# A change to a kernel

A Trainium2 kernel in Tile. Each change is traced through the code before it is run; then its result is given, and at the end why.

## The inputs

From the reference program:

~~~python
D_MODEL = 1024
BATCH = 1
SEQ = 256
DEPTH = 2
N_MIXERS = 4
HEADS_PER_GROUP = 4
GROUP_WIDTH = D_MODEL // N_MIXERS
HD = GROUP_WIDTH // HEADS_PER_GROUP
MIX_WIDTH = N_MIXERS * GROUP_WIDTH
NSA_HEADS = HEADS_PER_GROUP
NSA_CMP_LEN = 32
NSA_CMP_STRIDE = 16
NSA_CMP_HIDDEN = 4 * HD
NSA_SEL_LEN = 64
NSA_TOPK = 16
NSA_WINDOW = 512
DIFF_HEADS = HEADS_PER_GROUP
DIFF_QK_DIM = HD // 2
DIFF_V_DIM = HD
GLA_HEADS = HEADS_PER_GROUP
GLA_DK = HD // 2
GLA_DV = HD
GLA_GATE_RANK = 16
GLA_TAU = 16.0
HG_HEADS = HEADS_PER_GROUP
HG_DK = HD
HG_DV = HD
CHUNK = 64
Q_BLOCK = 128
D_FF = 7 * D_MODEL // 2
N_EXPERTS = 8
TOP_K = 2
D_FF_EXPERT = 7 * D_MODEL // 2
PLE_DIM = 256
EPS = 1e-6
NEG = -1e30
BIG = 1e30
IN_COLS = sum(IN_SPLITS)
kernel_name = 'hybrid_nsa_diff_gla_hgrn2_moe_block'
~~~

The reference program's inputs, by name, type and shape:

~~~text
x: float32 [1, 256, 1024]
p: float32 [2, 1, 256, 256]
norm_attn: float32 [2, 1024]
w_in: float32 [2, 1024, 3228]
w_out: float32 [2, 1024, 1024]
nsa_cmp_pos: float32 [2, 2, 32, 64]
nsa_cmp_w1: float32 [2, 2, 2048, 256]
nsa_cmp_w2: float32 [2, 2, 256, 64]
nsa_qk_gain: float32 [2, 4, 64]
diff_qk_gain: float32 [2, 2, 32]
diff_lambda: float32 [2, 4, 32]
diff_norm: float32 [2, 64]
gla_w_gate2: float32 [2, 16, 128]
gla_b_gate: float32 [2, 128]
gla_norm: float32 [2, 64]
hgrn_lb_logits: float32 [2, 256]
hgrn_norm: float32 [2, 64]
norm_ffn: float32 [2, 1024]
ffn_w_gate: float32 [1, 1024, 3584]
ffn_w_up: float32 [1, 1024, 3584]
ffn_w_down: float32 [1, 3584, 1024]
moe_router: float32 [1, 1024, 8]
moe_w_gate: float32 [1, 8, 1024, 3584]
moe_w_up: float32 [1, 8, 1024, 3584]
moe_w_down: float32 [1, 8, 3584, 1024]
ple_norm: float32 [2, 1024]
ple_w_gate: float32 [2, 1024, 1024]
ple_w_proj: float32 [2, 256, 1024]
~~~

## The kernel

This version passes the check below. Parts that the changes do not touch are left out, as marked.

~~~python
# ... lines 1 to 5 stand in the diff
from concourse import mybir
from concourse._compat import with_exitstack
F32 = mybir.dt.float32
F32R = mybir.dt.float32r
BF16 = mybir.dt.bfloat16
U8 = mybir.dt.uint8
I32 = mybir.dt.int32
# ... lines 13 to 15 left out
AX = mybir.AxisListType
P = 128
D = 1024
NK = D // P
DEPTH = 2
EPS = 1e-6
NEG = -1e30
N_EXP = 8
NB = 7
RAW = 2048
PAR = {}
_o = 0
for _n, _w in (("lam", 128), ("dn", 64), ("gn", 64), ("rn", 64), ("lb", 512), ("cg", 6), ("pos", 32),
               ("w2", 256), ("wg2", 128), ("router", 64)):
    PAR[_n] = slice(_o, _o + _w)
    _o += _w
# ... lines 32 to 65 stand in the diff
    def act_copy(o, i, scale=1.0):
        S.activation(o, i, AF.Copy, scale=scale)
# ... lines 68 to 76 stand in the diff
                plan.extend((A["ffn_gu"][2 * f2], A["ffn_gu"][2 * f2 + 1], A["ffn_dn"][f2]))
        else:
            gu = [(e, b) for e in range(N_EXP) for b in range(NB)]
            for n, (e, b) in enumerate(gu):
                plan.extend(A["moe_gu"][e, b, t] for t in range(4))
                if n:
                    e1, b1 = gu[n - 1]
                    plan.extend(A["moe_dn"][e1, 2 * b1 + t] for t in range(2))
            plan.extend(A["moe_dn"][N_EXP - 1, 2 * (NB - 1) + t] for t in range(2))
# ... lines 86 to 91 left out
    def load_next():
        if at[0] < len(plan):
            src = plan[at[0]]
# ... lines 95 to 99 left out
    def pop():
        while at[0] < min(at[1] + BUFS["raw"] - 1, len(plan)) or at[0] <= at[1]:
            load_next()
        at[1] += 1
        return ring.pop(0)
    def split(x, o_hi, o_lo):
        act_copy(o_hi, x)
        V.tensor_tensor(o_lo, x, f(o_hi), op=ALU.subtract)
    def pop_split():
        r = pop()
        n = r.shape[1]
        hi, lo = T("hi", [P, RAW], F32R)[:, :n], T("lo", [P, RAW], F32R)[:, :n]
        split(r, hi, lo)
        return hi, lo
    def mm3(o, lh, ll, rh, rl, start, stop):
        PE.matmul(o, lh, rh, start=start, stop=False)
        PE.matmul(o, lh, rl, start=False, stop=False)
        PE.matmul(o, ll, rh, start=False, stop=stop)
    def mm(o, l, r, start=True, stop=True):
        PE.matmul(o, l, r, start=start, stop=stop, skip_group_check=True)
    h = sb.tile([P, 2, D], F32, name="h")
    for t in range(2):
        nc.sync.dma_start(h[:, t, :], A["x"][t])
    cf = sb.tile([P, NCF], F32, name="cf")
    nc.sync.dma_start(cf, A["const_f"])
    one = sb.tile([P, 1], F32, name="one")
    V.memset(one, 1.0)
# ... lines 127 to 133 stand in the diff
        V.tensor_scalar(r[:n], ss[:n], EPS, None, op0=ALU.add)
# ... lines 135 to 141 stand in the diff
    def norm(g, cn):
        xh, xl = T("x", [P, NK, 256], F32R), T("x", [P, NK, 256], F32R)
        for t in range(2):
            ss = T("sm", [P, 1])
            S.activation(cn[:, t, :], h[:, t, :], AF.Square, scale=1.0 / 32.0, accum_out=ss)
            rs = rstd(ss, P, 1)
            V.scalar_tensor_tensor(cn[:, t, :], h[:, t, :], rs, g, op0=ALU.mult, op1=ALU.mult)
            transposed(cn, t, xh, xl)
        return xh, xl
    def transposed(x, t, xh, xl):
        for q in range(2):
            pt = PS("c", [P, 4, P])
            for c in range(4):
                transpose(pt[:, c, :], x[:, t, (4 * q + c) * P:(4 * q + c + 1) * P])
# ... lines 156 to 170 stand in the diff
                k = k0 + kk
                mm3(acc[t], xh[:, k, t * P:(t + 1) * P], xl[:, k, t * P:(t + 1) * P],
                    wh[:, kk, n0:n0 + n], wl[:, kk, n0:n0 + n], first and kk == 0, last and kk == nk - 1)
    def full_product(xh, xl):
        acc = [PS("w", [P, 2, 512]) for _ in range(2)]
        for q in range(4):
            wh, wl = pop_split()
            wh = wh.rearrange("p (k n) -> p k n", k=2)
            wl = wl.rearrange("p (k n) -> p k n", k=2)
            order = [(t, kk, n) for t in range(2) for kk in range(2) for n in range(2)]
            for t, kk, n in order:
                k = 2 * q + kk
                mm3(acc[t][:, n, :], xh[:, k, t * P:(t + 1) * P], xl[:, k, t * P:(t + 1) * P],
# ... lines 184 to 190 stand in the diff
        if i == 0:
            late_consts()
# ... lines 193 to 199 stand in the diff
            acc = PS("w", [P, 2, 512])
            for q in range(2):
                wh, wl = pop_split()
                wh = wh.rearrange("p (k n) -> p k n", k=4)
                wl = wl.rearrange("p (k n) -> p k n", k=4)
                tokens_x_w([acc[:, t, :424] for t in range(2)], xh, xl, 4 * q, 4, wh, wl, 0, 424,
                           q == 0, q == 1)
            if g4 == 0:
                act_copy(uA, acc[:, :, :284])
# ... lines 209 to 214 left out
        v_slc, v_win, d_v, g_v, r_i = 0, 64, 128, 384, 640
# ... lines 216 to 235 left out
        S.activation(e1, e1, AF.Exp, scale=-1.0)
        S.activation(e1, e1, AF.Ln, bias=one)
        ls = T("S4", [P, 2, 396])
        V.tensor_scalar(ls, z, 0.0, None, op0=ALU.min)
        V.tensor_tensor(ls, ls, e1, op=ALU.subtract)
        V.tensor_tensor(z[:, :, :256], ls[:, :, :256], z[:, :, :256], op=ALU.subtract)
        kp = T("S2", [P, 2, 256])
# ... lines 243 to 257 left out
        lh, ll = T("S4", [P, 2, 396], F32R), T("S4", [P, 2, 396], F32R)
        split(ls, lh, ll)
        def c_pair():
            wh, wl = pop_split()
            wh = wh.rearrange("p (k n) -> p k n", k=NK)
            wl = wl.rearrange("p (k n) -> p k n", k=NK)
            o = PS("c", [P, 2, 256])
            for c in range(2):
                for k in range(NK):
# ... lines 267 to 323 stand in the diff
        Xc = T("S4", [P, 2, 16, 32])
        G.memset(Xc, 0.0)
        for j in range(2):
            for s in range(2):
                rows = slice(64 * s, 64 * s + 64)
                srcv = bass.AP(tensor=pd.tensor, offset=pd[rows, j, s:s + 1].offset,
                               ap=[pd[rows].ap[0], (2, 16), (16, 15)])
                pos = par[rows, PAR["pos"]][:, j * 16:(j + 1) * 16].unsqueeze(2).to_broadcast([64, 16, 15])
                V.tensor_tensor(Xc[rows, j, :, :15], srcv, pos, op=ALU.add)
# ... lines 333 to 356 left out
        V.tensor_tensor(vbd, pcv[:, 1, :].unsqueeze(1).to_broadcast([P, 4, 64]),
                        cb[:, CB["bd"]].rearrange("p (h d) -> p h d", d=64), op=ALU.mult)
        kc2 = T("S1", [P, 2, 64])
        ssk = T("sm", [P, 1])
        S.activation(kc2[:32, 0, :], pcv[:32, 0, :], AF.Square, scale=0.125, accum_out=ssk[:32])
        rsk = rstd(ssk, 32, 1)
        V.tensor_scalar(kc2[:32], pcv[:32, 0, :].unsqueeze(1).to_broadcast([32, 2, 64]), rsk[:32], None,
                        op0=ALU.mult)
        pkc = PS("c", [P, 32])
# ... lines 366 to 454 stand in the diff
            S.activation(s2, po, AF.Square, scale=0.125)
            ss = T("sm", [P, 4])
            V.tensor_reduce(ss, s2, axis=AX.X, op=ALU.add)
            rs = rstd(ss, P, 4)
            V.tensor_tensor(osl, po, rs.unsqueeze(2).to_broadcast([P, 4, 64]), op=ALU.mult)
            if m == 1:
                V.tensor_tensor(osl, osl, ngain.unsqueeze(1).to_broadcast([P, 4, 64]), op=ALU.mult)
# ... lines 462 to 494 stand in the diff
                for a in range(4):
                    transpose(pt[:, a, :], p[:, a, kb * P:(kb + 1) * P])
                s = T("S2", [P, 4, P])
                if kb == 0:
                    act_copy(s, pt)
# ... lines 500 to 520 stand in the diff
            pt = PS("c", [P, P])
            transpose(pt, p.rearrange("p a b -> p (a b)"))
            pT = T("S1", [P, P])
            V.tensor_copy(pT, pt)
            po = PS("c", [P, 4, 64])
# ... lines 526 to 539 stand in the diff
        le = T("sm", [P, 2])
        V.tensor_reduce(le, lt, axis=AX.X, op=ALU.add)
        S.activation(le, le, AF.Exp)
# ... lines 543 to 563 stand in the diff
        mh, ml = T("x", [P, NK, 256], F32R), T("x", [P, NK, 256], F32R)
        for t in range(2):
            transposed(mix, t, mh, ml)
        acc = full_product(mh, ml)
        for t in range(2):
# ... lines 569 to 574 stand in the diff
        if i == 0:
            ffn(xh, xl)
        else:
            moe(cn, xh, xl, par)
        if tap:
            tap(i, "h2", h)
        pT = T("S2", [P, 2, 256])
        nc.scalar.dma_start(pT, A["p"][i])
        pTh, pTl = T("S2", [P, 2, 256], F32R), T("S2", [P, 2, 256], F32R)
        split(pT, pTh, pTl)
        wh, wl = pop_split()
        wh = wh.rearrange("p (k n) -> p k n", k=2)
        wl = wl.rearrange("p (k n) -> p k n", k=2)
# ... lines 588 to 597 left out
        g_attn = gain_row("norm_attn", i + 1) if i + 1 < DEPTH else None
        acc = full_product(xh, xl)
# ... lines 600 to 609 left out
    def lower_bound(par):
        l0, l1 = par[:, PAR["lb"]][:, :256], par[:, PAR["lb"]][:, 256:]
        m = T("S1", [P, 256])
        V.tensor_tensor(m, l0, l1, op=ALU.max)
        pq = T("S2", [P, 2, 256])
# ... lines 615 to 619 left out
        V.tensor_tensor(pq, pq, m.unsqueeze(1).to_broadcast([P, 2, 256]), op=ALU.mult)
# ... lines 621 to 624 left out
    def ffn(xh, xl):
        acc = [PS("w", [P, 2, 512]) for _ in range(2)]
        pend = []
        def down(f0):
            wh, wl = pop_split()
            wh = wh.rearrange("p (k n) -> p k n", k=2)
            wl = wl.rearrange("p (k n) -> p k n", k=2)
# ... lines 632 to 659 left out
    def moe(cn, xh, xl, par):
        rh, rl = T("sm2", [P, 64], F32R), T("sm2", [P, 64], F32R)
        split(par[:, PAR["router"]], rh, rl)
        pl = PS("c", [P, 2, 8])
# ... lines 664 to 669 left out
        mx = sb.tile([P, 2, 8], F32, name="mx")
# ... lines 671 to 676 left out
        iota8 = cf[:, CF["iota8"]]
# ... lines 678 to 696 left out
        tri, ones = cb[:, CB["tri"]], cb[:, CB["ones"]]
# ... lines 698 to 707 left out
        V.tensor_scalar(over, most, float(P), None, op0=ALU.is_gt)
        ch, cl = T("x", [P, 2, D], F32R), T("x", [P, 2, D], F32R)
        for t in range(2):
            split(cn[:, t, :], ch[:, t, :], cl[:, t, :])
        iota = cf[:, CF["iota"]]
        if stop != "noover":
            spill(ch, cl, pos, comb, over)
        sel, xg = {}, {}
        def gather(pr):
            s = T("S2", [P, 2, 2, P], F32R)
            for t in range(2):
# ... lines 719 to 725 stand in the diff
                    cc = slice((2 * c2 + c) * P, (2 * c2 + c + 1) * P)
# ... lines 727 to 735 stand in the diff
                st = T("S1", [P, 2, P], F32R)
                act_copy(st, o)
# ... lines 738 to 744 stand in the diff
                    wh, wl = pop_split()
                    wh = wh.rearrange("p (k n) -> p k n", k=4)
# ... lines 747 to 753 stand in the diff
            V.tensor_tensor(s, s, o[:, 1, :], op=ALU.mult)
            hid[e, b] = s
        def down(e, b):
            s = hid.pop((e, b))
            pt = PS("c", [P, 4, P])
            for c in range(4):
                transpose(pt[:, c, :], s[:, c * P:(c + 1) * P])
            hh, hl = T("S2", [P, 4, P], F32R), T("S2", [P, 4, P], F32R)
            split(pt, hh, hl)
            if b == 0:
                acc[e] = [PS("c", [P, 512]) for _ in range(2)]
            for q in range(2):
                wh, wl = pop_split()
                wh = wh.rearrange("p (k n) -> p k n", k=2)
                wl = wl.rearrange("p (k n) -> p k n", k=2)
                for kk in range(2):
                    c = 2 * q + kk
                    for n in range(2):
                        mm3(acc[e][n], hh[:, c, :], hl[:, c, :], wh[:, kk, n * 512:(n + 1) * 512],
                            wl[:, kk, n * 512:(n + 1) * 512], b == 0 and c == 0, b == NB - 1 and c == 3)
# ... lines 774 to 788 stand in the diff
        for e in range(N_EXP):
            for b in range(NB):
                if e == 0 and b == 0:
                    gather(0)
                if b == 5 and e % 2 == 1 and e + 1 < N_EXP:
                    gather(e // 2 + 1)
                gate_up(e, b)
                if last is not None:
# ... lines 797 to 799 left out
    def spill(ch, cl, pos, comb, over):
        iota = cf[:, CF["iota"]]
        rv = nc.values_load(over[0:1, 0:1], min_val=0, max_val=1)
        with tc.If(rv > 0):
            pd = dr.tile([N_EXP, P, 4], F32, name="slots")
            pk = sb.tile([P, N_EXP, 4], F32, name="pk")
# ... lines 806 to 809 left out
            with tc.For_i(0, N_EXP, 1) as e:
                pc = T("sm", [P, 1, 4])
                nc.sync.dma_start(pc, pd[bass.ds(e, 1)].rearrange("e p c -> p e c"))
                pc = pc[:, 0, :]
# ... lines 814 to 816 left out
                xg = T("S4", [P, NK, P])
# ... lines 818 to 825 left out
                po = PS("c", [P, 2, P])
# ... lines 827 to 830 left out
                acc = [PS("c", [P, 512]) for _ in range(2)]
# ... lines 832 to 859 left out
                for n in range(2):
                    act_copy(y[:, n * 512:(n + 1) * 512], acc[n])
                for t in range(2):
                    for n in range(2):
                        o = PS("c", [P, 512])
                        mm(o, sT[:, t, :], y[:, n * 512:(n + 1) * 512])
                        hs = h[:, t, n * 512:(n + 1) * 512]
                        V.scalar_tensor_tensor(hs, o, pc[:, 2 + t:3 + t], hs, op0=ALU.mult, op1=ALU.add)
    g = g_next
    for i in range(DEPTH):
# ... lines 870 to 890 stand in the diff
    for g in range(4):
        for n in range(15):
            sel[32 * g + n, 32 * (g // 2) + n] = 1.0
    cf[:, CF["sel"]] = sel
    dup = np.zeros((P, 2, P), np.float32)
    for j in range(2):
        dup[64 * j + r % 64, j, r] = 1.0
    cf[:, CF["dup"]] = dup.reshape(P, -1)
    cf[:, CF["valid"]] = (r >= 31)[:, None]
    cf[:, CF["iota"]] = r[None]
    cf[:, CF["iota8"]] = np.arange(8)[None]
    import ml_dtypes
# ... lines 903 to 921 stand in the diff
            g = tok + i
            mid = g // B * B + B // 2
            lo, up = (mid, g) if g >= mid else (g + 1, mid - 1)
            for s in range(max(lo - tok, 0), min(up - tok, P - 1) + 1):
# ... lines 926 to 932 stand in the diff
            ple_w_gate, ple_w_proj):
    L = DEPTH
    c = np.ascontiguousarray
    o = {"x": c(x.reshape(2, P, D)), "norm_attn": c(norm_attn), "norm_ffn": c(norm_ffn), "ple_norm": c(ple_norm)}
    o["p"] = c(p.reshape(L, 256, 2, P).transpose(0, 3, 2, 1))
    wt = np.zeros((L, D, 1696), w_in.dtype)
# ... lines 939 to 945 left out
    def pairs(w):
# ... lines 947 to 960 left out
    par = np.zeros((L, P, NPAR), x.dtype)
# ... lines 962 to 966 left out
    cg = np.zeros((L, P, 6), x.dtype)
    qg = nsa_qk_gain
# ... lines 969 to 997 left out
~~~

## The check

Each version is built for the chip and then run in the instruction-level simulator with its race detector on. The run must end, and the outputs must be finite and agree with the reference within bounds. A version can fail by a data race, a semaphore race, a deadlock, NaN or inf, wrong values, a read of memory that it has not written, or a refusal by the build. The simulator fills memory that was never written with NaN and refuses most reads of bytes that still belong to an earlier tile. Tile gives a tile its slot at its first write; tiles of one tag take their slots in the order in which the code first writes them, while other ready work may be reordered; a deadlock over slots is found when the kernel is built. The race detector takes semaphore waits and drains, with what follows from them, as order. Queue order serves between TensorE's matmuls and transposes, except in the row-tile case below; on another engine it does not order a compute instruction's write after an earlier compute instruction's read, whatever the distance. It also counts as data races, when nothing orders them, two engines on one PSUM bank and 32-partition quadrant, reads included; two matmuls from different row tiles of one tiling mode into one bank and quadrant; and two Pool instructions in which different Q7 cores both read or both write the same 16 partitions, the cores being counted from each operand's start partition. A wait on an engine's compute instruction covers its earlier compute instructions. Most reads of SBUF or PSUM bytes last written under another tensor's name are refused, padding included.

## Change 1, to the kernel above

~~~diff
--- before.py
+++ after.py
@@ -1,5 +1,5 @@
 import math
-from contextlib import ExitStack
+from contextlib import ExitStack, contextmanager
 import numpy as np
 import concourse.bass as bass
 import concourse.tile as tile
@@ -32,34 +32,50 @@
 NPAR = _o
 CF = {}
 _o = 0
-for _n, _w in (("ident", 128), ("esel", 7 * 22), ("rsel", 7 * 128), ("sel", 64), ("dup", 256),
-               ("valid", 2), ("iota", 128), ("iota8", 8)):
+for _n, _w in (("ident", 128), ("esel", 3 * 10), ("rsel", 3 * 128), ("sel", 64), ("dup", 256), ("hm2", 2),
+               ("hm4", 4), ("hm2m", 2), ("hm4m", 4), ("hm4s", 4), ("valid", 2), ("iota", 128), ("iota8", 8)):
     CF[_n] = slice(_o, _o + _w)
     _o += _w
 NCF = _o
 CB = {}
 _o = 0
-for _n, _w in (("ident", 128), ("causal", 128), ("cmp", 256), ("tri", 128), ("ones", 128), ("bd", 256)):
+for _n, _w in (("ident", 128), ("causal", 128), ("cmp", 64), ("tri", 128), ("ones", 128), ("bd", 256)):
     CB[_n] = slice(_o, _o + _w)
     _o += _w
 NCB = _o
 LEVELS = (256, 128, 64, 32, 16, 8, 4, 2)
-MASKED = ((128, 64, 32), (16,), (8,), (4,), (2,))
 @with_exitstack
 def decoder_trunk(ctx: ExitStack, tc: tile.TileContext, A, out, stop=None, tap=None):
     nc = tc.nc
     sb = ctx.enter_context(tc.tile_pool(name="sb", bufs=1))
     ps = ctx.enter_context(tc.tile_pool(name="ps", bufs=1, space=bass.MemoryType.PSUM))
     dr = ctx.enter_context(tc.tile_pool(name="dr", bufs=1, space=bass.MemoryType.DRAM))
-    BUFS = {"raw": 5, "hi": 2, "lo": 2, "x": 2, "S8": 5, "S4": 5, "S2": 8, "S1": 10, "sm": 24, "sm2": 4,
-            "par": 1, "u2": 1, "w": 2, "c": 4}
-    cnt = [0]
+    BUFS = {"raw": 6, "hi": 2, "lo": 2, "x": 2, "g": 1, "par": 1, "sm": 24, "sm2": 4, "w": 2, "c": 4}
+    MIXER = {"S8": 3, "S4": 8, "S2": 7, "S1": 10}
+    FFN = {"hi+": 1, "lo+": 1, "S8": 2, "S4": 6, "S2": 8, "S1": 6}
+    count = [0]
+    turn = {}
+    phase = {}
+    @contextmanager
+    def phase_pool(name, bufs):
+        with tc.tile_pool(name=name, bufs=1, reuse_waits="tile") as pool:
+            phase.update(pool=pool, bufs=bufs)
+            yield
+            phase.clear()
     def T(tag, shape, dt=F32):
-        cnt[0] += 1
-        return sb.tile(shape, dt, name=f"{tag}_{cnt[0]}", tag=tag, bufs=BUFS[tag])
+        count[0] += 1
+        name = f"{tag}_{count[0]}"
+        if phase and tag + "+" in phase["bufs"]:
+            n = BUFS[tag] + phase["bufs"][tag + "+"]
+            turn[tag] = (turn.get(tag, -1) + 1) % n
+            if turn[tag] >= BUFS[tag]:
+                return phase["pool"].tile(shape, dt, name=name, tag=tag + "+", bufs=n - BUFS[tag])
+        if tag in BUFS:
+            return sb.tile(shape, dt, name=name, tag=tag, bufs=BUFS[tag])
+        return phase["pool"].tile(shape, dt, name=name, tag=tag, bufs=phase["bufs"][tag])
     def PS(tag, shape, dt=F32):
-        cnt[0] += 1
-        return ps.tile(shape, dt, name=f"p{tag}_{cnt[0]}", tag="p" + tag, bufs=BUFS[tag])
+        count[0] += 1
+        return ps.tile(shape, dt, name=f"p{tag}_{count[0]}", tag="p" + tag, bufs=BUFS[tag])
     V, S, G, PE = nc.vector, nc.scalar, nc.gpsimd, nc.tensor
     def f(ap):
         return ap.bitcast(F32)
@@ -68,9 +84,9 @@
     plan = []
     def plan_layer(i):
         plan.extend(A["win_t"][i, t] for t in range(8))
-        plan.extend(A["win_c"][i, t] for t in range(4))
+        plan.extend(A["win_c"][i, t] for t in range(2))
         plan.extend(A["cmp_w1"][i, t] for t in range(4))
-        plan.extend(A["win_c"][i, t] for t in range(4, 6))
+        plan.extend(A["win_c"][i, t] for t in range(2, 6))
         plan.extend(A["w_out"][i, t] for t in range(4))
         if i == 0:
             for f2 in range(14):
@@ -127,7 +143,7 @@
     ident = cf[:, CF["ident"]]
     def transpose(o, i):
         mm(o, i, ident[:i.shape[0], :i.shape[0]])
-    mhalf = sb.tile([P, 4], F32, name="mhalf")
+    mhalf = sb.tile([P, 8], F32, name="mhalf")
     V.memset(mhalf, -0.5)
     def rstd(ss, n, w):
         r = T("sm", [P, w])
@@ -135,7 +151,7 @@
         G.tensor_tensor(r[:n], r[:n], mhalf[:n, :w], op=ALU.pow)
         return r
     def gain_row(name, i):
-        g = T("S4", [P, D])
+        g = T("g", [P, D])
         src = A[name]
         nc.scalar.dma_start(g, bass.AP(tensor=src.tensor, offset=src.offset + i * D, ap=[[0, P], [1, D]]))
         return g
@@ -156,15 +172,15 @@
             split(pt, xh[:, 4 * q:4 * q + 4, t * P:(t + 1) * P], xl[:, 4 * q:4 * q + 4, t * P:(t + 1) * P])
     g_next = gain_row("norm_attn", 0)
     cb = sb.tile([P, NCB], BF16, name="cb")
-    msk = sb.tile([P, len(MASKED), P], U8, name="msk")
+    msk = sb.tile([P, 7, 64], U8, name="msk")
     tcat = sb.tile([P, 9 * P], F32R, name="tcat")
     identb = cb[:, CB["ident"]]
     def late_consts():
         nc.scalar.dma_start(cb, A["const_b"])
-        tf = T("S8", [P, 9 + len(MASKED), P])
+        tf = T("S8", [P, 9 * P + 7 * 64])
         nc.scalar.dma_start(tf, A["const_t"])
-        V.tensor_copy(tcat, tf[:, :9].rearrange("p a b -> p (a b)"))
-        V.tensor_copy(msk, tf[:, 9:])
+        V.tensor_copy(tcat, tf[:, :9 * P])
+        V.tensor_copy(msk.rearrange("p a b -> p (a b)"), tf[:, 9 * P:])
     def tokens_x_w(acc, xh, xl, k0, nk, wh, wl, n0, n, first, last):
         for kk in range(nk):
             for t in range(2):
@@ -184,7 +200,7 @@
                     wh[:, kk, n * 512:(n + 1) * 512], wl[:, kk, n * 512:(n + 1) * 512],
                     k == 0, k == NK - 1)
         return acc
-    def layer(i, g_attn):
+    def mixers(i, g_attn):
         lam_init = 0.8 - 0.6 * math.exp(-0.3 * i)
         par = T("par", [P, NPAR])
         nc.scalar.dma_start(par, A["params"][i])
@@ -193,7 +209,7 @@
         cg = par[:, PAR["cg"]]
         cn = T("S8", [P, 2, D])
         xh, xl = norm(g_attn, cn)
-        uA = T("u2", [P, 2, 284])
+        uA = T("S4", [P, 2, 284])
         Vt = T("S8", [P, 2, 900])
         gt = T("S4", [P, 2, 512])
         for g4 in range(4):
@@ -267,57 +283,45 @@
                     mm3(o[:, c, :], wh[:, k, c * P:(c + 1) * P], wl[:, k, c * P:(c + 1) * P],
                         xh[:, k, :], xl[:, k, :], k == 0, k == NK - 1)
             return o
-        qk = [T("S2", [P, 2, 256]) for _ in range(3)]
         o = c_pair()
-        V.tensor_copy(qk[0][:, 0, :], o[:, 0, :])
-        V.tensor_scalar(qk[0][:, 1, :], o[:, 1, :], 32.0 ** -0.5, None, op0=ALU.mult)
-        o = c_pair()
-        for c in range(2):
-            act_copy(qk[1 + c][:, 1, :], o[:, c, :])
-        pk = PS("c", [P, 2, 256])
-        for c in range(2):
-            for t in range(2):
-                transpose(pk[:, c, t * P:(t + 1) * P], kp[:, t, c * P:(c + 1) * P])
-        for c in range(2):
-            act_copy(qk[1 + c][:, 0, :], pk[:, c, :])
-        X = []
-        for c in range(3):
-            src = slice(268, 396) if c == 0 else slice((c - 1) * P, c * P)
-            E = T("S8", [P, 8, 256])
-            for t in range(2):
-                pe_ = PS("w", [P, 8, P])
-                for n in range(2):
-                    r = tcat[:, (t + 4 * n) * P:(t + 4 * n + 4) * P]
-                    mm(pe_[:, 4 * n:4 * n + 4, :], lh[:, t, src], r, True, False)
-                    mm(pe_[:, 4 * n:4 * n + 4, :], ll[:, t, src], r, False, True)
-                sc = 1.0 / 16.0 if c == 0 else 1.0
-                if t == 0:
-                    S.activation(E[:, :, :P], pe_, AF.Exp, scale=sc)
-                else:
-                    S.activation(E[:, 1:, P:], pe_[:, :7, :], AF.Exp, scale=sc)
-                    S.activation(E[:, 0, P:], pe_[:, 7, :], AF.Exp, scale=sc)
-            for n, B in enumerate(LEVELS):
-                w = B // 2
-                src = qk[c]
-                a = bass.AP(tensor=src.tensor, offset=src.offset,
-                            ap=[src.ap[0], (B, 256 // B), (256 + w, 2), (1, w)])
-                ev = E[:, n, :].rearrange("p (b s r) -> p b s r", s=2, r=w)
-                V.tensor_tensor(ev, ev, a, op=ALU.mult)
-            X.append(E)
-        nr = T("S8", [P, 7, 256])
-        pst = PS("c", [22, 256])
-        def take(o, c, n, col):
-            sq = T("S1", [P, 256])
-            S.activation(sq, o[:, c, :], AF.Square)
-            mm(pst, cf[:, CF["esel"]][:, n * 22:(n + 1) * 22], sq, n == 0, n == 6)
-            V.tensor_scalar(nr[:, n, :], o[:, c, :], cg[:, col:col + 1], None, op0=ALU.mult)
-        o = c_pair()
-        take(o, 0, 0, 0)
-        take(o, 1, 1, 0)
-        o = c_pair()
-        take(o, 0, 2, 1)
+        pst = PS("c", [10, 256])
+        esel = cf[:, CF["esel"]]
+        kn = T("S1", [P, 256])
+        V.tensor_scalar(kn, o[:, 0, :], cg[:, 1:2], None, op0=ALU.mult)
+        sq = T("S1", [P, 256])
+        S.activation(sq, o[:, 0, :], AF.Square)
+        mm(pst, esel[:, :10], sq, True, False)
         kv = T("S1", [P, 256])
         V.tensor_copy(kv, o[:, 1, :])
+        o = c_pair()
+        dk = T("S2", [P, 2, 256])
+        V.tensor_scalar(dk, o, cg[:, 4:5], None, op0=ALU.mult)
+        sq = T("S2", [P, 2, 256])
+        S.activation(sq, o, AF.Square)
+        for c in range(2):
+            mm(pst, esel[:, 10 * c + 10:10 * c + 20], sq[:, c, :], False, c == 1)
+        var = T("S1", [10, 256])
+        V.tensor_scalar(var, pst, EPS, None, op0=ALU.add)
+        rst = T("S1", [10, 256])
+        S.activation(rst, var, AF.Ln)
+        S.activation(rst, rst, AF.Exp, scale=-0.5)
+        tmp = T("S1", [10, 256])
+        V.scalar_tensor_tensor(tmp, rst, -0.5, var, op0=ALU.mult, op1=ALU.mult)
+        V.tensor_tensor(tmp, tmp, rst, op=ALU.mult)
+        V.scalar_tensor_tensor(rst, tmp, 1.5, rst, op0=ALU.add, op1=ALU.mult)
+        rsel = cf[:10, CF["rsel"]]
+        pr = PS("c", [P, 256])
+        mm(pr, rsel[:, :P], rst)
+        V.tensor_tensor(kn, kn, pr, op=ALU.mult)
+        pr = PS("c", [P, 2, 256])
+        for c in range(2):
+            mm(pr[:, c, :], rsel[:, (c + 1) * P:(c + 2) * P], rst)
+        V.tensor_tensor(dk, dk, pr, op=ALU.mult)
+        pdk = PS("c", [P, 2, 256])
+        for j in range(2):
+            mm(pdk[:, j, :], cf[:, CF["dup"]][:, j * P:(j + 1) * P], kn)
+        kd = T("S2", [P, 2, 256])
+        V.tensor_copy(kd, pdk)
         pd = PS("c", [P, 2, 256])
         for j in range(2):
             mm(pd[:, j, :], cf[:, CF["dup"]][:, j * P:(j + 1) * P], kv)
@@ -366,89 +370,33 @@
         transpose(pkc, kc2[:32].rearrange("p a b -> p (a b)"))
         kcT = T("sm2", [P, 32])
         S.activation(kcT, pkc, AF.Copy, scale=cg[:, 2:3])
-        for n, (c0, col) in enumerate(((3, 3), (5, 4))):
+        hm2, hm4 = cf[:, CF["hm2"]], cf[:, CF["hm4"]]
+        mgn, mgd = T("sm", [P, 2]), T("sm", [P, 4])
+        V.tensor_scalar(mgn, hm2, cg[:, 0:1], None, op0=ALU.mult)
+        V.tensor_scalar(mgd, hm4, cg[:, 3:4], None, op0=ALU.mult)
+        def spread(dst, src, m, n):
+            V.tensor_tensor(dst, src.unsqueeze(1).to_broadcast([P, n, 256]),
+                            m.unsqueeze(2).to_broadcast([P, n, 256]), op=ALU.mult)
+        def queries(n, m, hm, scale, q):
             o = c_pair()
-            take(o, 0, c0, col)
-            take(o, 1, c0 + 1, col)
-        var = T("S1", [22, 256])
-        V.tensor_scalar(var, pst, EPS, None, op0=ALU.add)
-        rst = T("S1", [22, 256])
-        S.activation(rst, var, AF.Ln)
-        S.activation(rst, rst, AF.Exp, scale=-0.5)
-        tmp = T("S1", [22, 256])
-        V.scalar_tensor_tensor(tmp, rst, -0.5, var, op0=ALU.mult, op1=ALU.mult)
-        V.tensor_tensor(tmp, tmp, rst, op=ALU.mult)
-        V.scalar_tensor_tensor(rst, tmp, 1.5, rst, op0=ALU.add, op1=ALU.mult)
-        for c0 in (0, 2, 4, 6):
-            n = min(2, 7 - c0)
-            pr = PS("c", [P, 2, 256])
-            for c in range(n):
-                mm(pr[:, c, :], cf[:22, CF["rsel"]][:, (c0 + c) * P:(c0 + c + 1) * P], rst)
-            V.tensor_tensor(nr[:, c0:c0 + n, :], nr[:, c0:c0 + n, :], pr[:, :n, :], op=ALU.mult)
-        if tap:
-            tap(i, "nr", nr)
-            tap(i, "V", Vt)
-        pdk = PS("c", [P, 2, 256])
-        for j in range(2):
-            mm(pdk[:, j, :], cf[:, CF["dup"]][:, j * P:(j + 1) * P], nr[:, 2, :])
-        kd = T("S2", [P, 2, 256])
-        V.tensor_copy(kd, pdk)
-        mix = T("hi", [P, 2, D])
-        def linear(gi, pairs, vcol):
-            A_T = []
-            for heads in pairs:
-                def levels(pl, n, t, s):
-                    tk = slice(t * P, (t + 1) * P)
-                    for hh, (c, r0, K) in enumerate(heads):
-                        if n is None:
-                            mm(pl[:, hh, s, :], qk[c][r0:r0 + K, 0, tk], qk[c][r0:r0 + K, 1, tk])
-                        else:
-                            e = X[c][r0:r0 + K, n, tk]
-                            mm(pl[:, hh, s, :], e, e)
-                def take_level(o, pl, n, s):
-                    if n is None:
-                        V.tensor_tensor(o, pl[:, :, s, :], ident.unsqueeze(1).to_broadcast([P, 2, P]), op=ALU.mult)
-                    else:
-                        V.copy_predicated(o, msk[:, n - 3, :].unsqueeze(1).to_broadcast([P, 2, P]), pl[:, :, s, :])
-                at_ = [T("S1", [P, 2, P]) for _ in range(3)]
-                fine = (None, 7, 6, 5)
-                for t in range(2):
-                    pl = PS("w", [P, 2, 4, P])
-                    for s, n in enumerate(fine):
-                        levels(pl, n, t, s)
-                    for s, n in enumerate(fine):
-                        take_level(at_[t], pl, n, s)
-                pl = PS("w", [P, 2, 4, P])
-                for t in range(2):
-                    levels(pl, 4, t, 2 * t)
-                    levels(pl, 3, t, 2 * t + 1)
-                    for n in (2, 1):
-                        B = LEVELS[n]
-                        w = B // 2
-                        for b in range(P // B):
-                            j0, i0 = t * P + b * B, t * P + b * B + w
-                            for hh, (c, r0, K) in enumerate(heads):
-                                e = X[c][r0:r0 + K, n]
-                                mm(pl[b * B:b * B + w, hh, 2 * t + 1, b * B + w:(b + 1) * B], e[:, j0:j0 + w],
-                                   e[:, i0:i0 + w])
-                for t in range(2):
-                    take_level(at_[t], pl, 4, 2 * t)
-                    take_level(at_[t], pl, 3, 2 * t + 1)
-                pl = PS("w", [P, 2, 4, P])
-                for hh, (c, r0, K) in enumerate(heads):
-                    e = X[c][r0:r0 + K, 0]
-                    mm(pl[:, hh, 0, :], e[:, :P], e[:, P:])
-                act_copy(at_[2], pl[:, :, 0, :])
-                A_T.append(at_)
+            sq = T("S2", [P, 2, 256])
+            S.activation(sq, o, AF.Square)
+            for c in range(2):
+                spread(q[:, c * n:(c + 1) * n, :], o[:, c, :], m, n)
+            pq = PS("c", [P, 2, 2 * n])
             for t in range(2):
-                po = PS("c", [P, 4, 64])
-                for a in range(4):
-                    at_ = A_T[a // 2]
-                    vs = slice(vcol + a * 64, vcol + a * 64 + 64)
-                    if t:
-                        mm(po[:, a, :], at_[2][:, a % 2, :], Vt[:, 0, vs], True, False)
-                    mm(po[:, a, :], at_[t][:, a % 2, :], Vt[:, t, vs], t == 0, True)
-                finish(2 + gi, t, po)
+                for c in range(2):
+                    mm(pq[:, t, c * n:(c + 1) * n], sq[:, c, t * P:(t + 1) * P], hm)
+            r = T("sm", [P, 2, 8])[:, :, :2 * n]
+            V.tensor_scalar(r, pq, EPS, None, op0=ALU.add)
+            G.tensor_tensor(r, r, mhalf[:, :2 * n].unsqueeze(1).to_broadcast([P, 2, 2 * n]), op=ALU.pow)
+            V.tensor_scalar(r, r, scale, None, op0=ALU.mult)
+            return r
+        qn = T("S4", [P, 4, 256])
+        rn = queries(2, mgn, cf[:, CF["hm2m"]], 64.0 ** -0.5, qn)
+        dq = T("S8", [P, 8, 256])
+        rd = queries(4, mgd, cf[:, CF["hm4m"]], 32.0 ** -0.5, dq)
+        mix = T("S8", [P, 2, D])
         def finish(m, t, po):
             osl = mix[:, t, m * 256:(m + 1) * 256].rearrange("p (h d) -> p h d", d=64)
             s2 = T("S1", [P, 4, 64])
@@ -462,33 +410,27 @@
             else:
                 V.tensor_tensor(osl, osl, gt[:, t, (m - 2) * 256:(m - 1) * 256].rearrange("p (h d) -> p h d", d=64),
                                 op=ALU.mult)
-        linear(0, [[(0, 32 * a, 32) for a in (2 * b, 2 * b + 1)] for b in range(2)], g_v)
-        linear(1, [[(1 + b, 64 * a, 64) for a in range(2)] for b in range(2)], r_i)
-        def scores(t, pairs):
+        def scores(t, qs, ka):
             nk = (t + 1) * P
-            o = PS("w", [P, 2, 2, 256])
-            for a in range(2):
-                for b in range(2):
-                    qa, ka = pairs[a][b]
-                    mm(o[:, a, b, :nk], qa[:, t * P:(t + 1) * P], ka[:, :nk], True, False)
-                    mm(o[:, a, b, t * P:nk], identb, cb[:, CB["causal"]], False, True)
-            return o[:, :, :, :nk]
-        def softmax(o, scale):
-            nk = o.shape[3]
-            mx = T("sm", [P, 2, 2])
-            V.tensor_reduce(mx, o.rearrange("p a b n -> p b a n"), axis=AX.X, op=ALU.max)
-            V.tensor_scalar(mx, mx, -scale, None, op0=ALU.mult)
-            p = T("S4" if nk > P else "S2", [P, 2, 2, nk])
-            sm = T("sm", [P, 2, 2])
-            for b in range(2):
-                for a in range(2):
-                    S.activation(p[:, b, a, :], o[:, a, b, :], AF.Exp, bias=mx[:, b, a:a + 1], scale=scale,
-                                 accum_out=sm[:, b, a:a + 1])
-            r = T("sm", [P, 2, 2])
+            o = PS("w" if t else "c", [P, 4, nk])
+            for a in range(4):
+                mm(o[:, a, :], qs[:, a, t * P:(t + 1) * P], ka[:, :nk], True, False)
+                mm(o[:, a, t * P:], identb, cb[:, CB["causal"]], False, True)
+            return o
+        def softmax(o, sc):
+            nk = o.shape[2]
+            mx = T("sm", [P, 4])
+            V.tensor_reduce(mx, o, axis=AX.X, op=ALU.max)
+            V.scalar_tensor_tensor(mx, mx, -1.0, sc, op0=ALU.mult, op1=ALU.mult)
+            p = T("S4" if nk > P else "S2", [P, 4, nk])
+            sm = T("sm", [P, 4])
+            for a in range(4):
+                S.activation(p[:, a, :], o[:, a, :], AF.Exp, bias=mx[:, a:a + 1], scale=sc[:, a:a + 1],
+                             accum_out=sm[:, a:a + 1])
+            r = T("sm", [P, 4])
             V.reciprocal(r, sm)
             return p, r
         def weighted(t, p, vof):
-            po = PS("c", [P, 4, 64])
             pts = []
             for kb in range(t + 1):
                 pt = PS("c", [P, 4, P])
@@ -500,21 +442,18 @@
                 else:
                     V.tensor_copy(s, pt)
                 pts.append(s)
+            po = PS("c", [P, 4, 64])
             for a in range(4):
                 for kb in range(t + 1):
                     mm(po[:, a, :], pts[kb][:, a, :], vof(a, kb), kb == 0, kb == t)
             return po
-        sc = 64.0 ** -0.5
-        qh = [nr[64 * (a % 2):64 * (a % 2) + 64, a // 2, :] for a in range(4)]
-        for t in range(2):
+        def nsa(t):
             osl = mix[:, t, 0:256].rearrange("p (h d) -> p h d", d=64)
-            pc = PS("w", [P, 2, 2, 256])
-            for a in range(2):
-                for b in range(2):
-                    mm(pc[:, a, b, :32], qh[2 * b + a][:, t * P:(t + 1) * P], kcT[64 * a:64 * a + 64, :], True, False)
-                    mm(pc[:, a, b, :32], identb, cb[:, CB["cmp"]][:, t * P:t * P + 32], False, True)
-            p, r = softmax(pc[:, :, :, :32], sc)
-            p, r = p.rearrange("p b a n -> p (b a) n"), r.rearrange("p b a -> p (b a)")
+            pc = PS("c", [P, 4, 32])
+            for a in range(4):
+                mm(pc[:, a, :], qn[:, a, t * P:(t + 1) * P], kcT, True, False)
+                mm(pc[:, a, :], identb, cb[:, CB["cmp"]][:, t * 32:(t + 1) * 32], False, True)
+            p, r = softmax(pc, rn[:, t, :])
             V.tensor_tensor(r, r, nsg[:, t, :, 0], op=ALU.mult)
             if t == 0:
                 V.tensor_scalar(r, r, cf[:, CF["valid"]][:, 0:1], None, op0=ALU.mult)
@@ -526,14 +465,23 @@
             mm(po, pT, vbd)
             V.tensor_tensor(osl, po, r.unsqueeze(2).to_broadcast([P, 4, 64]), op=ALU.mult)
             for br, vc in ((0, v_slc), (1, v_win)):
-                o = scores(t, [[(qh[2 * b + a], kd[64 * a:64 * a + 64, br, :]) for b in range(2)] for a in range(2)])
-                p, r = softmax(o, sc)
-                p, r = p.rearrange("p b a n -> p (b a) n"), r.rearrange("p b a -> p (b a)")
+                p, r = softmax(scores(t, qn, kd[:, br, :]), rn[:, t, :])
                 V.tensor_tensor(r, r, nsg[:, t, :, 1 + br], op=ALU.mult)
                 po = weighted(t, p, lambda a, kb: Vt[:, kb, vc:vc + 64])
                 tm = T("S1", [P, 4, 64])
                 V.tensor_tensor(tm, po, r.unsqueeze(2).to_broadcast([P, 4, 64]), op=ALU.mult)
                 V.tensor_tensor(osl, osl, tm, op=ALU.add)
+        def differential(t):
+            nk = (t + 1) * P
+            W = T("S4" if t else "S2", [P, 4, nk])
+            for c in range(2):
+                p, r = softmax(scores(t, dq[:, 4 * c:4 * c + 4, :], dk[:, c, :]), rd[:, t, 4 * c:4 * c + 4])
+                for a in range(2):
+                    r1 = r[:, 2 * a + 1:2 * a + 2]
+                    V.tensor_scalar(p[:, 2 * a + 1, :], p[:, 2 * a + 1, :], r1, lc, op0=ALU.mult, op1=ALU.mult)
+                    V.scalar_tensor_tensor(W[:, 2 * c + a, :], p[:, 2 * a, :], r[:, 2 * a:2 * a + 1],
+                                           p[:, 2 * a + 1, :], op0=ALU.mult, op1=ALU.subtract)
+            finish(1, t, weighted(t, W, lambda a, kb: Vt[:, kb, d_v + a * 64:d_v + a * 64 + 64]))
         lt = T("S1", [P, 2, 32])
         lam = par[:, PAR["lam"]].rearrange("p (a b d) -> p a b d", a=2, b=2)
         V.tensor_tensor(lt, lam[:, :, 0, :], lam[:, :, 1, :], op=ALU.mult)
@@ -543,21 +491,104 @@
         lc = T("sm", [P, 1])
         V.tensor_tensor(lc, le[:, 0:1], le[:, 1:2], op=ALU.subtract)
         V.tensor_scalar(lc, lc, lam_init, None, op0=ALU.add)
-        sc = 32.0 ** -0.5
-        for t in range(2):
-            nk = (t + 1) * P
-            W = T("S4" if t else "S2", [P, 4, nk])
-            for hd in range(2):
-                rows = [slice(64 * hd + 32 * a, 64 * hd + 32 * a + 32) for a in range(2)]
-                o = scores(t, [[(nr[r_, 3 + b, :], nr[r_, 5 + b, :]) for b in range(2)] for r_ in rows])
-                p, r = softmax(o, sc)
-                V.tensor_scalar(r[:, :, 1], r[:, :, 1], lc, None, op0=ALU.mult)
-                for b in range(2):
-                    V.tensor_scalar(p[:, b, 1, :], p[:, b, 1, :], r[:, b, 1:2], None, op0=ALU.mult)
-                    V.scalar_tensor_tensor(W[:, 2 * b + hd, :], p[:, b, 0, :], r[:, b, 0:1], p[:, b, 1, :],
-                                           op0=ALU.mult, op1=ALU.subtract)
-            po = weighted(t, W, lambda a, kb: Vt[:, kb, d_v + a * 64:d_v + a * 64 + 64])
-            finish(1, t, po)
+        nsa(0)
+        o = c_pair()
+        kg = T("S1", [P, 1, 256])
+        V.tensor_copy(kg[:, 0, :], o[:, 0, :])
+        qg = T("S4", [P, 4, 256])
+        spread(qg, o[:, 1, :], cf[:, CF["hm4s"]], 4)
+        self_g = T("S1", [P, 256])
+        V.scalar_tensor_tensor(self_g, o[:, 1, :], 32.0 ** -0.5, kg[:, 0, :], op0=ALU.mult, op1=ALU.mult)
+        pk = PS("c", [P, 2, 256])
+        for c in range(2):
+            for t in range(2):
+                transpose(pk[:, c, t * P:(t + 1) * P], kp[:, t, c * P:(c + 1) * P])
+        kr = T("S2", [P, 2, 256])
+        act_copy(kr, pk)
+        o = c_pair()
+        qr = T("S4", [P, 4, 256])
+        for c in range(2):
+            spread(qr[:, 2 * c:2 * c + 2, :], o[:, c, :], hm2, 2)
+        self_r = T("S2", [P, 2, 256])
+        V.tensor_tensor(self_r, o, kr, op=ALU.mult)
+        pd0 = PS("c", [P, 2, 8])
+        for t in range(2):
+            tk = slice(t * P, (t + 1) * P)
+            mm(pd0[:, t, :4], self_g[:, tk], hm4)
+            for c in range(2):
+                mm(pd0[:, t, 4 + 2 * c:6 + 2 * c], self_r[:, c, tk], hm2)
+        d0 = T("sm", [P, 2, 8])
+        V.tensor_copy(d0, pd0)
+        def halves(ap, B):
+            return ap.rearrange("p (b s r) -> p b s r", s=2, r=B // 2)
+        def decays(c):
+            src = slice(268, 396) if c == 0 else slice((c - 1) * P, c * P)
+            E = T("hi", [P, 8, 256])
+            for t in range(2):
+                pe_ = PS("w", [P, 8, P])
+                for n in range(2):
+                    r = tcat[:, (t + 4 * n) * P:(t + 4 * n + 4) * P]
+                    mm(pe_[:, 4 * n:4 * n + 4, :], lh[:, t, src], r, True, False)
+                    mm(pe_[:, 4 * n:4 * n + 4, :], ll[:, t, src], r, False, True)
+                sc = 1.0 / 16.0 if c == 0 else 1.0
+                if t == 0:
+                    S.activation(E[:, :, :P], pe_, AF.Exp, scale=sc)
+                else:
+                    S.activation(E[:, 1:, P:], pe_[:, :7, :], AF.Exp, scale=sc)
+                    S.activation(E[:, 0, P:], pe_[:, 7, :], AF.Exp, scale=sc)
+            kk = kg[:, 0, :] if c == 0 else kr[:, c - 1, :]
+            for n, B in enumerate(LEVELS):
+                lo = halves(E[:, n, :], B)[:, :, 0, :]
+                G.tensor_tensor(lo, lo, halves(kk, B)[:, :, 0, :], op=ALU.mult)
+            return E
+        def head_pair(E, q, d):
+            Z = T("lo", [P, 2, 8, P])
+            for n, B in enumerate(LEVELS):
+                up = halves(E[:, n, :], B)[:, :, 1, :]
+                for a in range(2):
+                    V.tensor_tensor(Z[:, a, n, :].rearrange("p (b r) -> p b r", r=B // 2), up,
+                                    halves(q[:, a, :], B)[:, :, 1, :], op=ALU.mult)
+            at_ = [T("S1", [P, 2, P]) for _ in range(3)]
+            for t in range(2):
+                pl = PS("w", [P, 8, 2, 64])
+                for n in range(1, 8):
+                    mm(pl[:, n, :, :], E[:, n, t * P:(t + 1) * P], Z[:, :, n, t * 64:(t + 1) * 64])
+                V.tensor_tensor(at_[t], ident.unsqueeze(1).to_broadcast([P, 2, P]),
+                                d[:, t, :].unsqueeze(2).to_broadcast([P, 2, P]), op=ALU.mult)
+                for n in range(7, 0, -1):
+                    B = LEVELS[n]
+                    r = B // 2
+                    nb = P // B
+                    for a in range(2):
+                        V.copy_predicated(halves(at_[t][:, a, :], B)[:, :, 1, :],
+                                          msk[:, n - 1, :].rearrange("p (b r) -> p b r", r=r),
+                                          pl[:, n, a, :].rearrange("p (b r) -> p b r", r=r))
+            po = PS("c", [P, 2, P])
+            mm(po, E[:, 0, :P], Z[:, :, 0, :])
+            act_copy(at_[2], po)
+            return at_
+        def linear_out(m, at4, vcol):
+            for t in range(2):
+                po = PS("c", [P, 4, 64])
+                for a in range(4):
+                    at_ = at4[a // 2]
+                    vs = slice(vcol + a * 64, vcol + a * 64 + 64)
+                    if t:
+                        mm(po[:, a, :], at_[2][:, a % 2, :], Vt[:, 0, vs], True, False)
+                    mm(po[:, a, :], at_[t][:, a % 2, :], Vt[:, t, vs], t == 0, True)
+                finish(m, t, po)
+        E = decays(0)
+        nsa(1)
+        a0 = head_pair(E, qg[:, 0:2, :], d0[:, :, 0:2])
+        a1 = head_pair(E, qg[:, 2:4, :], d0[:, :, 2:4])
+        E = decays(1)
+        differential(0)
+        linear_out(2, (a0, a1), g_v)
+        a0 = head_pair(E, qr[:, 0:2, :], d0[:, :, 4:6])
+        E = decays(2)
+        differential(1)
+        a1 = head_pair(E, qr[:, 2:4, :], d0[:, :, 6:8])
+        linear_out(3, (a0, a1), r_i)
         if tap:
             tap(i, "mix", mix)
         g_ffn = gain_row("norm_ffn", i)
@@ -569,6 +600,13 @@
             V.tensor_tensor(h[:, t, :], h[:, t, :], acc[t].rearrange("p a b -> p (a b)"), op=ALU.add)
         if tap:
             tap(i, "h1", h)
+        return par, g_ffn
+    def layer(i, g_attn):
+        with phase_pool(f"mixers{i}", MIXER):
+            par, g_ffn = mixers(i, g_attn)
+        with phase_pool(f"ffn{i}", FFN):
+            return feed_forward(i, par, g_ffn)
+    def feed_forward(i, par, g_ffn):
         cn = T("S8", [P, 2, D])
         xh, xl = norm(g_ffn, cn)
         g_ple = gain_row("ple_norm", i)
@@ -719,7 +757,8 @@
                 V.tensor_tensor(s[:, t], iota.unsqueeze(1).to_broadcast([P, 2, P]),
                                 pos[:, t, 2 * pr:2 * pr + 2].unsqueeze(2).to_broadcast([P, 2, P]),
                                 op=ALU.is_equal)
-            gh, gl = T("S8", [P, NK, 2, P], F32R), T("S8", [P, NK, 2, P], F32R)
+            gh = [T("S4", [P, NK, P], F32R) for _ in range(2)]
+            gl = [T("S4", [P, NK, P], F32R) for _ in range(2)]
             for c2 in range(4):
                 o = PS("c", [P, 2, 2, P])
                 for c in range(2):
@@ -727,9 +766,10 @@
                     for t in range(2):
                         mm(o[:, c], ch[:, t, cc], s[:, t], t == 0, False)
                         mm(o[:, c], cl[:, t, cc], s[:, t], False, t == 1)
-                split(o, gh[:, 2 * c2:2 * c2 + 2], gl[:, 2 * c2:2 * c2 + 2])
-            xg[pr] = (gh, gl)
+                for j in range(2):
+                    split(o[:, :, j, :], gh[j][:, 2 * c2:2 * c2 + 2], gl[j][:, 2 * c2:2 * c2 + 2])
             for j in range(2):
+                xg[2 * pr + j] = (gh[j], gl[j])
                 o = PS("c", [P, 2, P])
                 for t in range(2):
                     transpose(o[:, t, :], f(s[:, t, j, :]))
@@ -738,7 +778,7 @@
                 sel[2 * pr + j] = st
         hid, acc = {}, {}
         def gate_up(e, b):
-            gh, gl = xg[e // 2]
+            gh, gl = xg[e]
             o = PS("w", [P, 2, 512])
             for g in range(2):
                 for q in range(2):
@@ -747,7 +787,7 @@
                     wl = wl.rearrange("p (k n) -> p k n", k=4)
                     for kk in range(4):
                         k = 4 * q + kk
-                        mm3(o[:, g, :], gh[:, k, e % 2, :], gl[:, k, e % 2, :], wh[:, kk, :], wl[:, kk, :],
+                        mm3(o[:, g, :], gh[:, k, :], gl[:, k, :], wh[:, kk, :], wl[:, kk, :],
                             k == 0, k == NK - 1)
             s = T("S2", [P, 512])
             S.activation(s, o[:, 0, :], AF.Silu)
@@ -774,15 +814,14 @@
             if b == NB - 1:
                 scatter(e)
         def scatter(e):
-            y = T("S8", [P, 2, D], F32R)
+            st = sel.pop(e)
             for n in range(2):
-                split(acc[e][n], y[:, 0, n * 512:(n + 1) * 512], y[:, 1, n * 512:(n + 1) * 512])
-            st = sel.pop(e)
-            for t in range(2):
-                for n in range(2):
+                yh, yl = T("S2", [P, 512], F32R), T("S2", [P, 512], F32R)
+                split(acc[e][n], yh, yl)
+                for t in range(2):
                     o = PS("c", [P, 512])
-                    mm(o, st[:, t, :], y[:, 0, n * 512:(n + 1) * 512], True, False)
-                    mm(o, st[:, t, :], y[:, 1, n * 512:(n + 1) * 512], False, True)
+                    mm(o, st[:, t, :], yh, True, False)
+                    mm(o, st[:, t, :], yl, False, True)
                     hs = h[:, t, n * 512:(n + 1) * 512]
                     V.scalar_tensor_tensor(hs, o, comb[:, t, e:e + 1], hs, op0=ALU.mult, op1=ALU.add)
         last = None
@@ -870,21 +909,23 @@
         g = layer(i, g)
 T_COLS = ((2460, 2716), (640, 652), (1932, 1948), (1948, 2204), (2972, 3228), (448, 512), (576, 640),
           (1164, 1420), (1676, 1932), (2716, 2972))
-C_COLS = ((1548, 1676), (1420, 1548), (2204, 2460), (0, 256), (384, 448), (512, 576), (256, 320), (320, 384),
-          (652, 908), (908, 1164))
+C_COLS = ((384, 448), (512, 576), (256, 320), (320, 384), (908, 1164), (0, 256), (652, 908), (1548, 1676),
+          (1420, 1548), (2204, 2460))
 def _constants():
     r = np.arange(P)
     cf = np.zeros((P, NCF), np.float32)
     cf[:, CF["ident"]] = np.eye(P)
-    esel = np.zeros((P, 7, 22), np.float32)
-    rsel = np.zeros((P, 7, P), np.float32)
+    esel = np.zeros((P, 3, 10), np.float32)
+    rsel = np.zeros((P, 3, P), np.float32)
     row = 0
-    for c in range(7):
-        w = 64 if c < 3 else 32
+    for c, w in enumerate((64, 32, 32)):
         for b in range(P // w):
             esel[b * w:(b + 1) * w, c, row] = 1.0 / w
             rsel[row, c, b * w:(b + 1) * w] = 1.0
             row += 1
+    hm2, hm4 = np.eye(2).repeat(64, 0), np.eye(4).repeat(32, 0)
+    cf[:, CF["hm2"]], cf[:, CF["hm4"]] = hm2, hm4
+    cf[:, CF["hm2m"]], cf[:, CF["hm4m"]], cf[:, CF["hm4s"]] = hm2 / 64.0, hm4 / 32.0, hm4 * 32.0 ** -0.5
     cf[:, CF["esel"]] = esel.reshape(P, -1)
     cf[:, CF["rsel"]] = rsel.reshape(P, -1)
     sel = np.zeros((P, 64), np.float32)
@@ -903,19 +944,19 @@
     cb = np.zeros((P, NCB), np.float32)
     cb[:, CB["ident"]] = np.eye(P)
     cb[:, CB["causal"]] = np.where(r[None] <= r[:, None], 0.0, NEG)
-    ok = np.zeros((2, P, 4, 32), bool)
+    ok = np.zeros((P, 2, 32), bool)
     for t in range(2):
         for n in range(15):
-            ok[t, :, :, n] = (16 * n + 31 <= t * P + r)[:, None]
-    cb[:, CB["cmp"]] = np.where(ok, 0.0, NEG).transpose(1, 0, 2, 3).reshape(P, 256)
+            ok[:, t, n] = 16 * n + 31 <= t * P + r
+    ok[:, 0, 0] = True
+    cb[:, CB["cmp"]] = np.where(ok, 0.0, NEG).reshape(P, 64)
     cb[:, CB["tri"]] = r[:, None] < r[None]
     cb[:, CB["ones"]] = 1.0
     cb[:, CB["bd"]] = np.repeat(np.eye(4), 32, 0).repeat(64, 1)
-    m = np.zeros((P, len(MASKED), P), bool)
-    j, i = r[:, None], r[None]
-    for n, sizes in enumerate(MASKED):
-        for B in sizes:
-            m[:, n] |= (j // B == i // B) & (j % B < B // 2) & (i % B >= B // 2)
+    m = np.zeros((P, 7, 64), np.float32)
+    for n, B in enumerate(LEVELS[1:]):
+        i = r[r % B >= B // 2]
+        m[:, n] = (r[:, None] // B == i[None] // B) & (r[:, None] % B < B // 2)
     def seg(B, tok):
         t = np.zeros((P, P), np.float32)
         for i in range(P):
@@ -926,7 +967,7 @@
                 t[s, i] = 1.0
         return t
     tc_ = np.stack([seg(256, 0)] + [seg(B, 0) for B in LEVELS[1:]] + [seg(256, P)], 1)
-    return cf, cb.astype(ml_dtypes.bfloat16), np.concatenate([tc_, m], 1).astype(np.float32)
+    return cf, cb.astype(ml_dtypes.bfloat16), np.concatenate([tc_.reshape(P, -1), m.reshape(P, -1)], 1)
 def _layout(x, p, norm_attn, w_in, w_out, nsa_cmp_pos, nsa_cmp_w1, nsa_cmp_w2, nsa_qk_gain, diff_qk_gain,
             diff_lambda, diff_norm, gla_w_gate2, gla_b_gate, gla_norm, hgrn_lb_logits, hgrn_norm, norm_ffn,
             ffn_w_gate, ffn_w_up, ffn_w_down, moe_router, moe_w_gate, moe_w_up, moe_w_down, ple_norm,
~~~

### Trace

1. Hunks in order.
 - Imports add `contextmanager`. `CF` and `CB` are re-cut: esel 30, rsel 384, head masks, cmp 64.
 - Pools: `raw` goes 5 to 6, tag `g` is new with one buffer, and S8/S4/S2/S1 move to phase pools. The extra tags `hi+`/`lo+` exist only in `FFN`.
 - `plan_layer` now takes win_c 0–1, cmp_w1, then win_c 2–5.
 - `mhalf` becomes [P,8]; `gain_row` uses `g`; `msk` becomes [P,7,64]; `tf` becomes [P,1600].
 - `mixers`: uA moves to S4, c_pairs are reordered, and `queries`, `spread`, `decays`, `head_pair`, `linear_out`, `nsa` and `differential` are new. Scores use masked full-128-row queries.
 - `layer` splits into two phases. gather/gate_up/scatter use per-expert S4 tiles and S2 halves. The constants follow.

2. Weight order. `C_COLS` now gives pairs: NSA k (slc, win) + cmp k, v; diff k; NSA q; diff q; GLA k|q; HGRN q. Code pops: `o = c_pair()` for kn/kv, then dk, then the compression weights (pops in unprinted lines, 4 planned), then two `queries`, then `kg`/`qg`, then `qr`. That is 2 + 4 + 4, equal to the plan. Widths 64·4, 256, 256, 256, 128+128, 256 fill six tiles.

3. Norm of keys. `esel` blocks have rows 0–1 for w=64, 2–5 and 6–9 for w=32: ten rows, as `pst` has. The three matmuls are start, middle, stop in one bank, and no other tile shares that bank. `rsel[:, (c+1)*P:...]` spreads rows 2–9 to dk. Gains use columns 1 and 4, those the old code gave k and diff k. This closes.

4. Queries. For n=2, `q[:, c*2:(c+1)*2]` holds head 2c+s in its own 64 rows and zero elsewhere. `kd` repeats the key in both halves, so the 128-row product is the 64-row one. For n=4, dq slots 4c..4c+3 meet `dk[:, c, :]`. `pq` divides the square sums by 64 or 32 through hm2m/hm4m; r gets pow -0.5 on GpSimd (SBUF only), then the scale. `softmax` applies `sc` both to -max and inside Exp, consistent. Each V operation has at most one PSUM input: `o` in `spread`, `pr`, `o` against `kr`.

5. Does a row with every column masked overflow, now that scale is a per-row factor? For t=0, rows below 31 would have max about -1e30, where rounding of scale·x + bias could be enormous. `ok[:, 0, 0] = True` leaves column 0 open, and `valid` zeroes those rows' r. For t=1 every row has open columns. Closed.

6. Decayed attention. In `decays`, E level n is written for t=0 and t=1, then GpSimd multiplies the lower halves by the key. Upper halves stay pure decay, and Z takes upper × query. For B=2, Z has 128 entries of r=1; for B=128, 2 blocks of 64; for B=256, one block of 128. `pl[:, n]` uses E tokens tP..tP+127 and Z columns 64t..64t+63, the upper positions of that block. Mask row n-1 lists those i in order. Rows from E's upper halves are finite and masked. The diagonal comes from `d0`, whose columns 0–3 are GLA heads and 4–7 HGRN. Level 0 of `pl` is unwritten and unread; the loop stops at 1. Each later start in a bank clears bits only after the earlier single-matmul groups completed, so no partial sum is lost.

7. PSUM. w: 2 × 4 KiB, c: 4 × 2 KiB, eight banks. `[P,8,2,64]` and t=1 scores `[P,4,256]` are 4 KiB; t=0 scores are one bank. ScalarE and VectorE both read `o` in `queries`; the skill's PSUM page makes that a collision unless ordered. It is one tile in one bank, and Tile orders two engines on a bank of one tensor.

8. Slots in the mixers.
 - S8 (3): tf, cn, Vt, dq, mix. Live late: Vt, dq, mix; cn is done after `norm`. Fits.
 - S4 (8): in nsa(1) gt, lh, ll, qn, qg, qr plus p per branch: 6+2.
 - S2 (7): differential(0) has dk, kr, W, two p, one s, six.
 - S1 (10): two triples of `at_` plus finish scratch; the unprinted vbd tag may add one.
 - hi (2): E0 is finished before decays(2) asks. `mix` left hi, so E and the last weights do not contend with it.
 - g (1): each gain_row follows the norm that used the previous gain.

9. Slots in FFN. Gather writes gh0, gl0, gh1, gl1. At e=1, b=5 only gh1 and gl1 remain, so 2+4 = 6 S4, exactly the count. At e=3 it repeats. The old expert's tiles are released by matmuls that need nothing from the new gather. Scatter needs yh, yl in S2 of 8. S8 has 2: cn is split before `spill`; its `y` tag and the ffn tiles are in lines left out.

10. Phase ends. Tiles carried across, `par`, `g_ffn`, `h`, x, sm, live in `sb`. `feed_forward` makes cn, xh, xl itself; names in its unprinted tail cannot be checked. `reuse_waits="tile"` is builder behaviour that this trace does not check.

11. Space. Bytes: raw 49152, hi+lo 32768, x 16384, g 4096, par 5272 (1318 words), h 8192, cf 4064 (1016 words), cb 1664, msk 448, tcat 4608, sm2 1024: 127672. Mixer: 24576+32768+14336+10240 = 81920. Total 209592 against about 212,800, leaving about 3,200 for sm (24 × 64 = 1536, or 2304 if a 96-byte tile uses it) and small tiles: one, mhalf, mx, pk 256 together, plus unprinted ones. FFN is 16384+16384+24576+16384+6144 = 79872, less. The old sum on the same footing is 208776, so growth is 816. It fits on the printed lines.

12. GpSimd operands all start at partition 0, so core sharing raises nothing. Two pointer scalars `r1, lc` are both fp32. copy_predicated has a U8 mask and fp32 data of equal shape [P, nb, r].

13. Weighing: no fault was found. The riskiest new access is the masked copy from compacted `pl`; `m[:, n] = (r[:, None] // B == i[None] // B) & ...` closes it. The residual risks are the tight space and a slot cycle through unprinted tags. The forecast is a pass.

Verdict before the run: it passes the check (chance of passing: 79 in 100).

### Result

The version passed the check.

## Why change 1 passed

A near version produced NaN or inf:

~~~text
NonfiniteError: dt.float32@pc_122_800_set:[[128, 128], [1, 32]]_acted has 512 nonfinite elements, 12.5%
~~~

From that version to this one:

~~~diff
--- before.py
+++ after.py
@@ -949,4 +949,5 @@
         for n in range(15):
             ok[:, t, n] = 16 * n + 31 <= t * P + r
+    ok[:, 0, 0] = True
     cb[:, CB["cmp"]] = np.where(ok, 0.0, NEG).reshape(P, 64)
     cb[:, CB["tri"]] = r[:, None] < r[None]
~~~

The place most easily broken is the compressed-branch softmax at `t == 0`. Without `ok[:, 0, 0] = True`, rows 0 to 30 have no open column, since `16 * n + 31 <= t * P + r` fails for every n. The row maximum is then `NEG` itself.

The old code multiplied by the constant `64.0 ** -0.5`, which is 0.125, a power of two, so scale·x and the bias cancelled exactly. The new `V.scalar_tensor_tensor(mx, mx, -1.0, sc, ...)` rounds 1e30 times a per-row factor. The skill's ScalarE page says the activation forms scale·x + bias as one fused multiply-add, so the bias's rounding error survives. At this size it is enormous: Exp gives inf where it is positive and 0 where it is negative.

The near version's message fits. It names an activation over 128 rows by 32 columns of a `pc` tile, with 512 nonfinite elements, which equals 16 full rows of the 31 masked ones. The row-by-row sign is likely, not printed.

With the added line, column 0 stays open, the maximum is an ordinary score, and masked columns give 0. `V.tensor_scalar(r, r, cf[:, CF["valid"]][:, 0:1], ...)` then zeroes those rows' weights. That line alone would not suffice, because inf times 0 is NaN.

On a chip. No chip run of this version is shown, and a pass in the simulator leaves that open.

The trace in hindsight. The forecast was right, and step 5 decided it: it asked about wholly masked rows under a per-row scale and closed on `ok[:, 0, 0] = True` with `valid`. The near run confirms that suspicion. Step 13 ranked the masked copy from compacted `pl` as riskiest; the run shows the step 5 line was load-bearing too. The byte sums in step 11 recount correctly: 127672 + 81920 = 209592, and 208776 for the old kernel. The pass settles the doubts about space and slot cycles in steps 8, 9 and 11, and about `reuse_waits="tile"` and the carried names in step 10. Those steps rested partly on left-out lines.

To carry over. When a softmax's constant power-of-two scale becomes a per-row factor, check rows in which every column holds the large negative mask: scale·x + bias no longer cancels exactly, so leave a column open and zero the row afterwards.
